# Peer-phase weight streaming: one whole-unit DMA per buffer instead of two half-unit DMAs, with the second expert table re-laid on the host into packed units

A Trainium2 kernel in raw Bass, reviewed for correctness before it was run.

## The reference

~~~python
import jax, jax.numpy as jnp
from jax import lax
import numpy as np
D_MODEL = 2048
BATCH = 1
SEQ = 512
DEPTH = 1
D_PLE = 256
RMS_EPS = 1e-6
POOL_WINDOWS = (2, 4, 8, 16)
N_POOL_GROUPS = 4
POOL_GROUP_DIM = 128
D_POOL = N_POOL_GROUPS * POOL_GROUP_DIM
N_HEADS = 12
QK_NOPE_DIM = 128
QK_ROPE_DIM = 64
QK_HEAD_DIM = QK_NOPE_DIM + QK_ROPE_DIM
V_HEAD_DIM = 128
Q_LORA_RANK = 512
KV_LORA_RANK = 512
D_ATTN = N_HEADS * V_HEAD_DIM
ROPE_THETA = 10000.0
Q_BLOCK = 128
D_MIX = D_POOL + D_ATTN
D_IN = D_POOL + Q_LORA_RANK + KV_LORA_RANK + QK_ROPE_DIM
PEER_HEADS = 8
PEER_N_KEYS = 128
PEER_N_EXPERTS = PEER_N_KEYS * PEER_N_KEYS
PEER_TOPK = 16
PEER_HALF_DIM = 128
PEER_QUERY_DIM = 2 * PEER_HALF_DIM
PEER_TOKEN_CHUNK = 128
PEER_V_SCALE = 0.5
kernel_name = "hymba_pool_mla_peer_block"
def rmsnorm(x, g):
    xf = x.astype(jnp.float32)
    y = xf * lax.rsqrt(jnp.mean(xf * xf, axis=-1, keepdims=True) + RMS_EPS)
    return (y * g.astype(jnp.float32)).astype(x.dtype)
def rope_tables(positions):
    inv_freq = ROPE_THETA ** (-jnp.arange(0, QK_ROPE_DIM, 2, dtype=jnp.float32) / QK_ROPE_DIM)
    ang = positions.astype(jnp.float32)[..., None] * inv_freq
    return jnp.cos(ang), jnp.sin(ang)
def apply_rope(x, cos, sin):
    half = x.shape[-1] // 2
    x1, x2 = x[..., :half], x[..., half:]
    c = cos.astype(x.dtype)
    s = sin.astype(x.dtype)
    return jnp.concatenate([x1 * c - x2 * s, x2 * c + x1 * s], axis=-1)
def pool_mixer(xp, pool_w, pool_scale):
    b, s, _ = xp.shape
    xg = xp.astype(jnp.float32).reshape(b, s, N_POOL_GROUPS, POOL_GROUP_DIM)
    csum = jnp.cumsum(xg, axis=1)
    t = jnp.arange(s)
    outs = []
    for gi, w in enumerate(POOL_WINDOWS):
        c = csum[:, :, gi]
        lag = jnp.pad(c[:, :s - w], ((0, 0), (w, 0), (0, 0)))
        cnt = jnp.minimum(t + 1, w).astype(jnp.float32)[None, :, None]
        outs.append((c - lag) / cnt - xg[:, :, gi])
    pooled = jnp.stack(outs, axis=2).astype(xp.dtype)
    mixed = jnp.einsum('bsgc,gcd->bsgd', pooled, pool_w).reshape(b, s, D_POOL)
    return mixed * pool_scale
def mla_attention(q_c, kv_c, k_r, q_norm_g, w_uq, kv_norm_g, w_ukv, cos, sin):
    b, s, _ = q_c.shape
    q = (rmsnorm(q_c, q_norm_g) @ w_uq).reshape(b, s, N_HEADS, QK_HEAD_DIM)
    q_nope = q[..., :QK_NOPE_DIM]
    q_rope = apply_rope(q[..., QK_NOPE_DIM:], cos[:, :, None], sin[:, :, None])
    kv = (rmsnorm(kv_c, kv_norm_g) @ w_ukv).reshape(b, s, N_HEADS, QK_NOPE_DIM + V_HEAD_DIM)
    k_nope = kv[..., :QK_NOPE_DIM]
    v = kv[..., QK_NOPE_DIM:]
    k_rope = apply_rope(k_r, cos, sin)
    scale = QK_HEAD_DIM ** -0.5
    outs = []
    for qb in range(s // Q_BLOCK):
        q0 = qb * Q_BLOCK
        kend = q0 + Q_BLOCK
        sc = (jnp.einsum('bqhd,bkhd->bhqk', q_nope[:, q0:kend], k_nope[:, :kend])
              + jnp.einsum('bqhr,bkr->bhqk', q_rope[:, q0:kend], k_rope[:, :kend]))
        sc = sc.astype(jnp.float32) * scale
        causal = jnp.arange(kend)[None, :] <= (q0 + jnp.arange(Q_BLOCK))[:, None]
        sc = jnp.where(causal, sc, jnp.float32(-1e30))
        pr = jax.nn.softmax(sc, axis=-1).astype(v.dtype)
        outs.append(jnp.einsum('bhqk,bkhd->bqhd', pr, v[:, :kend]))
    o = jnp.concatenate(outs, axis=1)
    return o.reshape(b, s, D_ATTN)
def peer_ffn(xn, wq, sub_keys, u, v):
    b, s, d = xn.shape
    t = b * s
    xt = xn.reshape(t, d)
    q = (xt @ wq).reshape(t, PEER_HEADS, 2, PEER_HALF_DIM)
    sc = jnp.einsum('thpc,hpnc->thpn', q, sub_keys).astype(jnp.float32)
    top_v, top_i = lax.top_k(sc, PEER_TOPK)
    kk = PEER_TOPK * PEER_TOPK
    cand_v = (top_v[:, :, 0, :, None] + top_v[:, :, 1, None, :]).reshape(t, PEER_HEADS, kk)
    cand_id = (top_i[:, :, 0, :, None] * PEER_N_KEYS + top_i[:, :, 1, None, :]).reshape(t, PEER_HEADS, kk)
    best_v, best_pos = lax.top_k(cand_v, PEER_TOPK)
    expert = jnp.take_along_axis(cand_id, best_pos, axis=-1)
    gate = jax.nn.softmax(best_v, axis=-1).astype(xn.dtype)
    n_chunks = t // PEER_TOKEN_CHUNK
    def chunk_fn(args):
        xc, ec, gc = args
        hc = jnp.einsum('cd,chkd->chk', xc, u[ec])
        ac = gc * jax.nn.gelu(hc)
        return jnp.einsum('chk,chkd->cd', ac, v[ec])
    out = lax.map(chunk_fn, (
        xt.reshape(n_chunks, PEER_TOKEN_CHUNK, d),
        expert.reshape(n_chunks, PEER_TOKEN_CHUNK, PEER_HEADS, PEER_TOPK),
        gate.reshape(n_chunks, PEER_TOKEN_CHUNK, PEER_HEADS, PEER_TOPK)))
    return out.reshape(b, s, d)
def setup_inputs(seed: int = 0) -> dict:
    key = jax.random.key(seed)
    ks = jax.random.split(key, 24)
    f32 = jnp.float32
    nrm = lambda k, shape, sc: jax.random.normal(k, shape, f32) * sc
    gain = lambda k, shape: 1.0 + 0.02 * jax.random.normal(k, shape, f32)
    L = DEPTH
    return {
        "x": jax.random.normal(ks[0], (BATCH, SEQ, D_MODEL), f32),
        "p": jax.random.normal(ks[1], (DEPTH, BATCH, SEQ, D_PLE), f32),
        "positions": jnp.broadcast_to(jnp.arange(SEQ, dtype=jnp.int32), (BATCH, SEQ)),
        "mix_norm_g": gain(ks[2], (L, D_MODEL)),
        "w_in": nrm(ks[3], (L, D_MODEL, D_IN), D_MODEL ** -0.5),
        "pool_w": nrm(ks[4], (L, N_POOL_GROUPS, POOL_GROUP_DIM, POOL_GROUP_DIM), POOL_GROUP_DIM ** -0.5),
        "pool_scale": gain(ks[5], (L, D_POOL)),
        "q_norm_g": gain(ks[6], (L, Q_LORA_RANK)),
        "w_uq": nrm(ks[7], (L, Q_LORA_RANK, N_HEADS * QK_HEAD_DIM), Q_LORA_RANK ** -0.5),
        "kv_norm_g": gain(ks[8], (L, KV_LORA_RANK)),
        "w_ukv": nrm(ks[9], (L, KV_LORA_RANK, N_HEADS * (QK_NOPE_DIM + V_HEAD_DIM)), KV_LORA_RANK ** -0.5),
        "w_o": nrm(ks[10], (L, D_MIX, D_MODEL), D_MIX ** -0.5),
        "ffn_norm_g": gain(ks[11], (L, D_MODEL)),
        "peer_wq": nrm(ks[12], (L, D_MODEL, PEER_HEADS * PEER_QUERY_DIM), D_MODEL ** -0.5),
        "peer_sub_keys": nrm(ks[13], (L, PEER_HEADS, 2, PEER_N_KEYS, PEER_HALF_DIM), PEER_HALF_DIM ** -0.5),
        "peer_u": nrm(ks[14], (L, PEER_N_EXPERTS, D_MODEL), D_MODEL ** -0.5),
        "peer_v": nrm(ks[15], (L, PEER_N_EXPERTS, D_MODEL), PEER_V_SCALE),
        "ple_norm_g": gain(ks[16], (L, D_MODEL)),
        "ple_w_gate": nrm(ks[17], (L, D_MODEL, D_MODEL), D_MODEL ** -0.5),
        "ple_w_proj": nrm(ks[18], (L, D_PLE, D_MODEL), D_PLE ** -0.5),
        "final_norm_g": gain(ks[19], (D_MODEL,)),
    }
def reference(x, p, positions, mix_norm_g, w_in, pool_w, pool_scale, q_norm_g, w_uq,
              kv_norm_g, w_ukv, w_o, ffn_norm_g, peer_wq, peer_sub_keys, peer_u, peer_v,
              ple_norm_g, ple_w_gate, ple_w_proj, final_norm_g):
    cos, sin = rope_tables(positions)
    h = x
    o1 = D_POOL
    o2 = o1 + Q_LORA_RANK
    o3 = o2 + KV_LORA_RANK
    for i in range(DEPTH):
        z = rmsnorm(h, mix_norm_g[i]) @ w_in[i]
        y_pool = pool_mixer(z[..., :o1], pool_w[i], pool_scale[i])
        y_attn = mla_attention(z[..., o1:o2], z[..., o2:o3], z[..., o3:],
                               q_norm_g[i], w_uq[i], kv_norm_g[i], w_ukv[i], cos, sin)
        h = h + jnp.concatenate([y_pool, y_attn], axis=-1) @ w_o[i]
        h = h + peer_ffn(rmsnorm(h, ffn_norm_g[i]), peer_wq[i], peer_sub_keys[i], peer_u[i], peer_v[i])
        gate = jax.nn.sigmoid(rmsnorm(h, ple_norm_g[i]) @ ple_w_gate[i])
        h = h + gate * (p[i] @ ple_w_proj[i])
    return rmsnorm(h, final_norm_g)
_drawn_inputs = setup_inputs
def setup_inputs(seed=0):
    import zlib
    import numpy as np
    out = dict(_drawn_inputs(seed))
    spreads = {}
    factors = {'pool_scale': 18.488,
     'q_norm_g': 5.738,
     'kv_norm_g': 4.477,
     'ple_norm_g': 64.0,
     'final_norm_g': 8.472,
     'ffn_norm_g': 5.907}
    for name, (base, spread) in spreads.items():
        noise = np.random.default_rng([zlib.crc32(name.encode()), seed]).standard_normal(out[name].shape)
        drawn = base * np.exp(spread * noise) if base else spread * noise
        out[name] = __import__('jax').numpy.asarray(drawn.astype(out[name].dtype))
    for name, factor in factors.items():
        out[name] = (out[name] * factor).astype(out[name].dtype)
    return out
~~~

## The kernel before

This version passed the check below.

Parts that the change does not touch are left out, as marked.

~~~python
from contextlib import ExitStack
import concourse.bass as bass
import numpy as np
from concourse import mybir
F32 = mybir.dt.float32
F32R = mybir.dt.float32r
BF16 = mybir.dt.bfloat16
U32 = mybir.dt.uint32
I32 = mybir.dt.int32
ALU = mybir.AluOpType
ACT = mybir.ActivationFunctionType
AX = mybir.AxisListType
P = 128
T = 512
D = 2048
DC = D // P
TC = T // P
EPS = 1e-6
HEADS = 12
LC = 512 // P
QK = 192
SCALE = QK ** -0.5
WINDOWS = (2, 4, 8, 16)
PH = 8
TOPK = 16
NK = 128
HK = PH * TOPK
TD = 352
TCD = TD // P + 1
TK = 32
D_PLE = 256
U_IN = 0
N_IN = 13
U_HEAD0 = U_IN + N_IN
HEAD_HALF = 6
U_V = U_HEAD0 + 1
N_V = HEADS // 4
U_HEAD = U_V + N_V - 1
U_WO = U_HEAD + HEADS
U_WQ = U_WO + DC
GROUP = 4
N_GROUPS = NK // GROUP
U_ALONE = U_WQ + 2 * PH + 2 * (PH - 1)
ALONE = 12
U_BLOCK = U_ALONE + ALONE
PAIRS = 4
PLAIN = ALONE - PAIRS
U_PEER = U_WQ + 2 * PH + N_GROUPS
PER_GROUP = 7
N_PEER = PER_GROUP * N_GROUPS
U_PROJ = U_PEER + N_PEER
U_AHEAD = U_PEER + 1 + PER_GROUP
N_AHEAD = U_PROJ - U_AHEAD
U_GATE = U_PROJ + 2
C_IDENT, C_IOTA, C_MASK, C_DUP = 0, 128, 256, 384
C_GAIN = 512
G_MIX, G_FFN, G_PLE, G_FIN, G_Q, G_KV, G_POOL = (C_GAIN + o for o in (0, 16, 32, 48, 64, 68, 72))
N_GAIN = 76
TB = 32
N_TB = TD // TB
PUT_TB = P // TB
ONE_TB = N_TB - PUT_TB
OH = 8
N_OH = ONE_TB * TB // OH
RUN = 4
ROWS = HK
EARLY = 16
PER_G = 10
ROWS_B = TK
ALL_ROWS = ROWS + ROWS_B
G_DOT = (ALL_ROWS - EARLY) // PER_G
def build_block(nc, x_t, p_t, positions, gains, consts, rope_cols, pool_inv, w_in, pool_w, w_head, w_v,
                w_o, w_q, keys, u_t, u_rows, v, w_proj, w_gate, out_t):
    ctx = ExitStack()
    with ctx:
        base = (nc.sbuf_base + 63) // 64 * 64
        h_dram = nc.dram_tensor("spilled_scores", (N_GROUPS, P, TD), F32, kind="Internal").ap()
        g_dram = nc.dram_tensor("gate_matrix", (N_TB, P, NK, TB), F32, kind="Internal").ap()
        def at(name, offset, shape, dtype=F32):
            return nc.alloc_sbuf_tensor_at(name, shape, dtype, offset=base + offset)
        K = 1024
        raw = [at(f"raw{s}", 4 * K * s, [P, 8, P]) for s in range(2)]
        w_hi = [at(f"w_hi{s}", (8 + 8 * s) * K, [P, 16, P], F32R) for s in range(2)]
        w_lo = [at(f"w_lo{s}", (24 + 8 * s) * K, [P, 16, P], F32R) for s in range(2)]
        h_at, one, two, rest = 40 * K, 72 * K, 136 * K, 200 * K
        h = at("h", h_at, [P, DC, T])
        x1_hi = at("x1_hi", one, [P, DC, T], F32R)
        v_all = at("v_all", one, [P, DC, T])
        x1_lo = at("x1_lo", one + 32 * K, [P, DC, T], F32R)
        x2_hi = at("x2_hi", two, [P, DC, T], F32R)
        x2_lo = at("x2_lo", two + 32 * K, [P, DC, T], F32R)
        w_hi.append(x2_hi[:, :, TD:TD + P])
        w_lo.append(x2_lo[:, :, TD:TD + P])
        ident = at("ident", rest, [P, P])
        iota = at("iota", rest + 512, [P, P])
        ones = at("ones", rest + K, [P, P])
        ident_b = at("ident_b", rest + K + 512, [P, P], BF16)
        mask_b = at("mask_b", rest + K + 768, [P, P], BF16)
        gain = at("gain", rest + 2 * K, [P, N_GAIN])
        rope_c = at("rope_c", rest + 2 * K + 320, [P, 3])
        p_inv = at("p_inv", rest + 2 * K + 352, [P, 4, 16])
# ... lines 102 to 104 left out
        rinv = at("rinv", rest + 3 * K, [P, T])
        table = at("table", rest + 5 * K, [P, T])
        acc = table
        x_rows = at("x_rows", rest + 7 * K, [P, D])
        zeros = x_rows
# ... lines 110 to 169 left out
        one_ij = [at(f"one_ij{i}", one + 9856 + 4 * K * i, [P, 2 * OH, NK // RUN, RUN], BF16) for i in range(2)]
        one_g = [at(f"one_g{i}", one + 9856 + 8 * K + 6 * K * i, [P, 3 * OH, NK // RUN, RUN], BF16) for i in range(2)]
        iota_b = at("iota_b", one + 9856 + 20 * K, [P, NK // RUN, RUN], BF16)
        g_blk = [at(f"g_blk{i}", one + (30 + 16 * i) * K, [P, NK, TB]) for i in range(2)]
        h_out = at("h_out", one + 62 * K, [P, TD])
        H = TD * 4
        a_hi = [at(f"a_hi{i}", one + H * i, [P, TD], F32R) for i in range(5)]
        a_lo = [at(f"a_lo{i}", one + H * (5 + i), [P, TD], F32R) for i in range(5)]
        g_tile = [at(f"g_tile{i}", one + 10 * H + 4 * H * i, [P, N_TB, GROUP, TB]) for i in range(2)]
        h_s = at("h_s", one + 18 * H, [P, TD])
        h_g = at("h_g", one + 19 * H, [P, TD])
        h_a = at("h_a", one + 20 * H, [P, TD])
        h_pre = [at(f"h_pre{i}", one + (21 + i) * H, [P, TD]) for i in range(2)]
        row_acc = x_rows
        x_rows_b = at("x_rows_b", one + 32 * K - 256, [P, D])
        row_acc_b = x_rows_b
        stage_b = [at("stage_b0", rest + 5 * K, [P, 4, P]), at("stage_b1", one + 60 * K, [P, 4, P])]
        raw_b = [at(f"raw_b{s}", one + (56 + 4 * s) * K - 256, [P, 8, P]) for s in range(2)]
        row = [at(f"row{i}", o, [P, D]) for i, o in enumerate((8 * K, 24 * K, one + 40 * K - 256, one + 48 * K - 256))]
        pt = at("pt", one + 40 * K - 256, [P, 2, T])
        pt_hi = at("pt_hi", one + 44 * K - 256, [P, 2, T], F32R)
        pt_lo = at("pt_lo", one + 48 * K - 256, [P, 2, T], F32R)
        sq_h = [at(f"sq_h{i}", one + (52 + 2 * i) * K - 256, [P, T]) for i in range(2)]
        proj = at("proj", one, [P, DC, T])
        g_pre = at("g_pre", one + 56 * K, [P, T])
        g_sig = at("g_sig", one + 58 * K, [P, T])
        g_mul = at("g_mul", one + 60 * K, [P, T])
        bank = [ctx.enter_context(nc.psum_tensor(f"bank{i}", [P, T], F32)) for i in range(8)]
        def sem(name):
            return ctx.enter_context(nc.semaphore(name))
        raw_loaded = [sem(f"raw_loaded{s}") for s in range(2)]
        raw_ahead = [[sem(f"raw_ahead{x}{s}") for s in range(2)] for x in range(2)]
        hi_ready = sem("hi_ready")
        lo_ready = sem("lo_ready")
        weights_used = sem("weights_used")
        const_in = sem("const_in")
        small_in = sem("small_in")
        x_in = [sem(f"x_in{i}") for i in range(4)]
        consts_done = sem("consts_done")
        x1_hi_ready = sem("x1_hi_ready")
        x1_ready = sem("x1_ready")
        sq_ready = sem("sq_ready")
        x_added = sem("x_added")
        win_step = sem("win_step")
        rope_step = sem("rope_step")
        rope_sin = sem("rope_sin")
        stat_sum, stat_var, stat_std, stat_inv = (sem(f"stat_{n}") for n in ("sum", "var", "std", "inv"))
        in_out = sem("in_out")
        lat_sq = sem("lat_sq")
        lat_norm = sem("lat_norm")
# ... lines 220 to 292 left out
        PER_TOPK = 22
        ROPE_STEPS = 11
        ACC = DC + 1
        def a_slot(m, par):
            return m if m or not par else GROUP
        def head_block(j):
            return j if j < HEAD_HALF else j - HEAD_HALF + 8
# ... lines 300 to 302 left out
            return tensor[:, bass.ds(n, 1), :].rearrange("p a t -> p (a t)")
        def row_loads(k):
            return k // 2 + 1 if k < EARLY else (k - EARLY) // 4 + 1 + (EARLY // 2 if k % 4 < 2 else 0)
        def a_places(g):
            return (0, 1, 2, 3, 4, 5, 6, 8) if g < 2 else (0, 1, 2, 3, 4, 6, 7, 9)
        def b_places(g):
            return (7, 9, 10, 11) if g < 2 else (5, 8)
        def first_place(g):
            return EARLY + 12 * g if g < 2 else EARLY + 4 + PER_G * g
        def peer_unit(g, k):
            return g * PER_GROUP + U_PEER + 1 + k
        def peer_slot(k, par):
            return (U_PEER + 1 + k + par) % 2
        def ahead_buffer(k, par):
            return (7 * par + k + 1) % 2
        def ahead_loaded(g, k, par):
            return 56 * g + (8 * (k - ahead_buffer(k, par)) - 40)
        raw_two = (raw_b, raw)
        U_SPARE, U_HOME = U_ALONE + 2, peer_unit(N_GROUPS - 1, 0)
        def place(u, slot, rows=False):
            if slot == 0 and (U_SPARE <= u < U_HOME if isinstance(u, int) else rows):
                return 2
            return slot
        def spilled(n):
            return n * GROUP + GROUP - 1
        block = ctx.enter_context(nc.Block())
        @block.sync
        def _(sp):
            def load_unit(u, halves, parts=(0, 1)):
                for s in parts:
                    if not isinstance(u, int) or u > 0:
                        sp.wait_ge(lo_ready, 2 * u - 1 + s)
                    dst, src = halves(s)
                    sp.dma_start(dst, src).then_inc(raw_loaded[s], 16)
            def load_peer(g, k, par, halves, first=False):
                if first:
                    return load_unit(peer_unit(g, k), halves(raw))
                x = ahead_buffer(k, par)
                for s in range(2):
                    sp.wait_ge(lo_ready, 2 * peer_unit(g, k) - 3 + s)
                    dst, src = halves(raw_two[x])(s)
                    sp.dma_start(dst, src).then_inc(raw_ahead[x][s], 16)
            def packed(w, n, raw=raw):
                return lambda s: (raw[s][:, :, :], w[n, :, 8 * s:8 * s + 8, :])
            def v_part(g, quarter, raw=raw):
                vr = v.rearrange("(g m e) (q c) -> g q e m c", g=N_GROUPS, m=GROUP, q=4)
                return lambda s: (raw[s][:, :, :].rearrange("p (m c) e -> p m (c e)", m=2),
                                  vr[g, quarter, :, 2 * s:2 * s + 2, :])
            sp.dma_start(gain[:, :], gains).then_inc(small_in, 16)
            for i in range(4):
                if i < 2:
                    load_unit(0, packed(w_in, 0), parts=(i,))
                sp.dma_start(h[:, 4 * i:4 * i + 4, :], x_t[:, 4 * i:4 * i + 4, :]).then_inc(x_in[i], 16)
            sp.dma_start(ident[:, :], consts[:, C_IDENT:C_IDENT + P]).then_inc(const_in, 16)
            sp.dma_start(iota[:, :], consts[:, C_IOTA:C_IOTA + P]).then_inc(const_in, 16)
            sp.dma_start(mask_f[:, :], consts[:, C_MASK:C_MASK + P]).then_inc(const_in, 16)
            sp.dma_start(dup[:, :], consts[:, C_DUP:C_DUP + P]).then_inc(const_in, 16)
            sp.dma_start(rope_c[:, :], rope_cols).then_inc(const_in, 16)
            sp.dma_start(p_inv[:, :, :], pool_inv).then_inc(const_in, 16)
            sp.dma_start(pool_wt[:, :, :], pool_w).then_inc(const_in, 16)
            sp.dma_start(pos_i[:, :], positions.to_broadcast([P, T])).then_inc(const_in, 16)
            with sp.Fori(1, N_IN) as n:
                load_unit(n, packed(w_in, n))
            def head_w(n):
                return lambda s: (raw[s][:, 0:HEAD_HALF, :], w_head[n, :, HEAD_HALF * s:HEAD_HALF * (s + 1), :])
            load_unit(U_HEAD0, head_w(0))
            for n in range(N_V):
                load_unit(U_V + n, packed(w_v, n))
            load_unit(U_HEAD + 1, head_w(1))
            sp.wait_ge(pool_mixed, 4)
            for i in range(4):
                sp.dma_start(h[:, 4 * i:4 * i + 4, :], x_t[:, 4 * i:4 * i + 4, :]).then_inc(x_again, 16)
            sp.wait_ge(zeros_made, 1)
            for n in range(2, HEADS):
                load_unit(n + U_HEAD, head_w(n))
                if n - 2 < 2 * PUT_TB:
                    b, half = divmod(n - 2, 2)
                    sp.dma_start(g_dram[b, :, 64 * half:64 * half + 64, :],
                                 zeros[:, :].rearrange("p (i t) -> p i t", t=TB)).then_inc(zeros_stored, 16)
            with sp.Fori(0, DC) as n:
                load_unit(n + U_WO, packed(w_o, n))
            load_unit(U_WQ, packed(w_q, 0))
            sp.wait_ge(weights_used, U_WQ)
            sp.dma_start(k_all[:, :, :], keys).then_inc(keys_in, 16)
            load_unit(U_WQ + 1, packed(w_q, 1))
            with sp.Fori(1, PH) as i:
                for k in range(2):
                    load_unit(4 * i + U_WQ - 2 + 2 * k, packed(w_q, 2 * i + k))
                    load_unit(4 * i + U_WQ - 1 + 2 * k, packed(u_t, spilled(2 * i - 2 + k)))
            def load_alone(e):
                load_unit(U_ALONE + e, packed(u_t, spilled(2 * (PH - 1) + e) if U_ALONE + e < U_PEER else U_ALONE + e - U_PEER))
            for e in range(PLAIN + 2):
                load_alone(e)
# ... lines 396 to 404 left out
                    load_alone(PLAIN + 2 * b + 2)
                    load_alone(PLAIN + 2 * b + 3)
                else:
                    load_alone(ALONE + b + 2)
                store_block(b, b % 2)
            for s in range(2):
                sp.wait_ge(g_stored[s], 16 * (ONE_TB // 2))
            sp.wait_ge(g_first, 16)
            sp.wait_ge(gates_put, 16 * TOPK * PH)
            sp.wait_ge(spill_stored, 16 * N_GROUPS)
            def load_g(g, par):
                sp.dma_start(g_tile[par][:, :, :, :],
                             g_dram[:, :, bass.ds(g * GROUP, GROUP), :].rearrange("b j i t -> j b i t")
                             ).then_inc(g_in[par], 16)
                sp.dma_start(h_pre[par][:, :], h_dram[g]).then_inc(h_in[par], 16)
            def peer_group(g, par, first=False, last=False):
                if not first:
                    for m in range(1, GROUP - 1):
                        load_peer(g, m - 1, par, lambda b: packed(u_t, g * GROUP + m, b))
                if first:
                    load_peer(g, 2, par, lambda b: packed(u_t, (g + 1) * GROUP, b), first=True)
                    load_g(g + 1, 1 - par)
                elif not last:
                    sp.wait_ge(e_gated, GROUP * g)
                    load_g(g + 1, 1 - par)
                    load_peer(g, 2, par, lambda b: packed(u_t, (g + 1) * GROUP, b))
                for q in range(4):
                    load_peer(g, 3 + q - (1 if last else 0), par, lambda b: v_part(g, q, b), first=first)
            load_g(0, 0)
            peer_group(0, 0, first=True)
            sp.wait_ge(g_stored[0], 16 * ((ONE_TB + 1) // 2))
            sp.wait_ge(stage_b_used, 4)
            peer_group(1, 1)
            with sp.Fori(1, N_GROUPS // 2 - 1) as g2:
                peer_group(2 * g2, 0)
                peer_group(2 * g2 + 1, 1)
            peer_group(N_GROUPS - 2, 0)
            sp.wait_ge(row_done, 2 * ALL_ROWS)
            sp.dma_start(pt[:, :, :], p_t).then_inc(p_in, 16)
            peer_group(N_GROUPS - 1, 1, last=True)
            for n in range(2):
                load_unit(U_PROJ + n, packed(w_proj, n))
            with sp.Fori(0, DC) as n:
                load_unit(n + U_GATE, packed(w_gate, n))
            for i in range(DC // 2):
                sp.wait_ge(fin_ready, 2 * i + 2)
                sp.dma_start(out_t[:, 2 * i:2 * i + 2, :], proj[:, 2 * i:2 * i + 2, :]).then_inc(out_stored, 16)
            sp.wait_ge(out_stored, 16 * (DC // 2))
        @block.tensor
        def _(pe):
            def passes(out, blk, slot, m_hi, m_lo, first, last):
                pe.matmul(out, w_hi[slot][:, blk, :], m_hi, start=first, stop=False)
                pe.matmul(out, w_hi[slot][:, blk, :], m_lo, start=False, stop=False)
                return pe.matmul(out, w_lo[slot][:, blk, :], m_hi, start=False, stop=last)
            def half_in(u, s):
                pe.wait_ge(lo_ready, 2 * u + 1 + s)
            def unit(u, slot, out, x_hi, x_lo, before=None, quarter_done=None):
                for b in range(16):
# ... lines 463 to 471 left out
            def all_x1(tensor):
                return lambda b: tensor[:, b, :]
            def dense_x2(tensor):
                return lambda b: tensor[:, b, 0:TD]
            def unit_x1(u, slot, k, **more):
                unit(u, slot, bank[k][:, :], all_x1(x1_hi), all_x1(x1_lo), **more)
# ... lines 478 to 481 left out
            def in_unit(u, slot):
# ... lines 483 to 486 left out
                unit_x1(u, slot, slot)
            def x_sum(quarter):
                if quarter == 1:
                    pe.wait_ge(x_added, 2)
                    pe.matmul(bank[7][:, :], ones[:, :], x_acc[0][:, :], start=True, stop=False)
                    pe.matmul(bank[7][:, :], ones[:, :], x_acc[1][:, :], start=False, stop=True).then_inc(stat_sum, 1)
            unit_x1(0, 0, 0, before=lambda b: pe.wait_ge(x1_ready, b + 1))
            unit_x1(1, 1, 1)
            unit_x1(2, 0, 2, quarter_done=x_sum)
# ... lines 496 to 521 left out
            def scores(hd):
                pe.wait_ge(act_proj, 2 * hd + 2)
                pe.wait_ge(dve_proj, hd + 1)
                for t in range(TC):
                    n = (t + 1) * P
                    ts = slice(t * P, n)
                    out = bank[2 + t]
                    pe.matmul(out[:, 0:n], q_n[:, ts], k_n[:, 0:n], start=True, stop=False)
                    pe.matmul(out[:, 0:n], q_r[:, ts], key_r[:, 0:n], start=False, stop=False)
                    pe.matmul(out[:, ts], ident_b[:, :], mask_b[:, :], start=False, stop=True)\
                      .then_inc(scores_done, 1)
            def turn_probs(hd, t):
# ... lines 534 to 571 left out
            def values(n):
                slot = (U_V + n) % 2
                for t in range(TC):
# ... lines 575 to 580 left out
                    for c in range(LC):
# ... lines 582 to 584 left out
                        lo_c = w_lo[slot][:, 4 * c:4 * c + 4, :].rearrange("p h d -> p (h d)")
                        pe.matmul(out, l_hi[1][:, c, ts], hi_c, start=(c == 0), stop=False)
                        pe.matmul(out, l_hi[1][:, c, ts], lo_c, start=False, stop=False)
                        mm = pe.matmul(out, l_lo[1][:, c, ts], hi_c, start=False, stop=(c == LC - 1))
# ... lines 589 to 691 left out
            for e in range(6, PLAIN):
                alone(e)
            def g_group(q, s, first=False):
                pe.wait_ge(oh_g, q + 1)
                for half in range(2):
# ... lines 697 to 707 left out
            def g_pair(b):
                for j in range(2):
                    def half_done(quarter):
                        if quarter % 2:
                            e = 2 * j + quarter // 2
                            g_group(b * (TB // OH) + e, e % 2, first=b == 0 and e == 0)
                    e = PLAIN + 2 * b + j
# ... lines 715 to 718 left out
            def groups(b):
                return lambda e: g_group(b * (TB // OH) + e, e % 2)
            def turn_acc(i):
                if i >= 2:
# ... lines 723 to 738 left out
            def first_product(u, slot, b, scaled):
                if scaled is not None:
                    pe.wait_ge(e_scaled, scaled)
                unit_dense(u, slot, b)
            def second_product(g, par, q, u, slot, first=False):
                if q == 0:
                    pe.wait_ge(e_ready, GROUP * g + GROUP)
                half_in(u, 0)
                half_in(u, 1)
                for c in range(4):
                    if not (first and q == 0):
                        pe.wait_ge(v_added, 16 * g + 4 * q - 3 + c)
                    for m in range(GROUP):
                        a = a_slot(m, par)
                        mm = passes(bank[2 + c][:, 0:TD], 4 * m + c, slot, a_hi[a][:, :], a_lo[a][:, :],
                                    m == 0, m == GROUP - 1)
                    mm.then_inc(v_done if c < 3 else weights_used, 1)
            def peer_group(g, par, first=False, last=False, turn=False):
                for k, scaled in enumerate((g * GROUP, g * GROUP + 1, g * GROUP + 3)[:2 if last else 3]):
                    first_product(peer_unit(g, k), peer_slot(k, par), (1 + k + par) % 2,
                                  scaled=None if first and k == 0 else scaled)
                    if first and k != 1:
# ... lines 761 to 769 left out
                for q in range(4):
                    k = 3 + q - (1 if last else 0)
                    second_product(g, par, q, peer_unit(g, k), place(peer_unit(g, k), peer_slot(k, par), rows=True), first)
            peer_group(0, 0, first=True)
            peer_group(1, 1)
            with pe.Fori(1, N_GROUPS // 2 - 1) as g2:
                peer_group(2 * g2, 0)
                peer_group(2 * g2 + 1, 1)
            peer_group(N_GROUPS - 2, 0, turn=True)
            peer_group(N_GROUPS - 1, 1, last=True)
            pe.wait_ge(p_ready, 2)
            for n in range(DC):
# ... lines 782 to 786 left out
                elif 2 <= n < 6:
                    pe.wait_ge(v_added, 16 * N_GROUPS - 5 + n)
                for c in range(2):
                    mm = passes(bank[n % 8][:, :], b + c, u % 2, pt_hi[:, c, :], pt_lo[:, c, :], c == 0, c == 1)
# ... lines 791 to 806 left out
        def _(act):
            def hi(u, slot, halves=(0, 1), n=8, ahead=0):
                slot = place(u, slot)
                for s in halves:
                    act.wait_ge(raw_loaded[s], 16 * u + (16 - 16 * ahead))
                    if s == 0 and not (isinstance(u, int) and u < 2):
                        act.wait_ge(weights_used, u - 1)
                    act.activation(w_hi[slot][:, 8 * s:8 * s + n, :], raw[s][:, 0:n, :], ACT.Copy)\
                       .then_inc(hi_ready, 1)
            def hi_peer(g, k, par, halves=(0, 1), first=False):
                u, slot = peer_unit(g, k), peer_slot(k, par)
                if first:
                    return hi(u, slot, halves)
                slot = place(u, slot, rows=True)
                if isinstance(u, int) and U_HOME <= u < U_HOME + 2:
                    act.wait_ge(row_done, 2 * ALL_ROWS)
                x = ahead_buffer(k, par)
                for s in halves:
                    act.wait_ge(raw_ahead[x][s], ahead_loaded(g, k, par))
                    if s == 0:
                        act.wait_ge(weights_used, u - 1)
                    act.activation(w_hi[slot][:, 8 * s:8 * s + 8, :], raw_two[x][s][:, :, :], ACT.Copy).then_inc(hi_ready, 1)
            def alone():
                act.wait_ge(small_in, 16)
            def std(k, buf):
                act.wait_ge(stat_var, k + 1)
                act.activation(buf[:, :], buf[:, :], ACT.Sqrt).then_inc(stat_std, 1)
            act.wait_ge(small_in, 16)
            for i in range(4):
                if i < 2:
                    hi(0, 0, halves=(i,))
                act.wait_ge(x_in[i], 16)
                for c in range(4 * i, 4 * i + 4):
                    act.activation(x1_hi[:, c, :], h[:, c, :], ACT.Copy, scale=gain[:, c:c + 1])\
                       .then_inc(x1_hi_ready, 1)
            hi(1, 1)
            for c in range(DC):
                if c == 12:
                    hi(2, 0)
# ... lines 846 to 850 left out
            act.wait_ge(rope_step, ROPE_STEPS)
            act.activation(table[:, :], ang[:, :], ACT.Sin).then_inc(rope_sin, 1)
            def latent_sq(i):
                act.wait_ge(in_out, 4 * i + 4)
# ... lines 855 to 1045 left out
            def g_pair(b):
# ... lines 1047 to 1057 left out
                g_evict(b, s, 3)
            def g_block(b, last=False):
                s, e = b % 2, ALONE + b
                g_free(b)
# ... lines 1062 to 1090 left out
            def third_hi(c):
                act.wait_ge(v_added, 16 * (N_GROUPS - 1) + c + 1)
                act.wait_ge(acc_added, 5)
                act.activation(x2_hi[:, c, :], h[:, c, :], ACT.Copy,
# ... lines 1095 to 1097 left out
                act.activation(sq_h[c % 2][:, :], h[:, c, :], ACT.Square).then_inc(h3_sq, 1)
            def peer_group(g, par, first=False, last=False):
                p = g * GROUP + 1
                def between(k, j, a):
# ... lines 1102 to 1185 left out
        def _(dve):
            def lo(u, slot, halves=(0, 1), n=8):
                slot = place(u, slot)
                for s in halves:
                    dve.wait_ge(hi_ready, 2 * u + s + 1)
                    dve.tensor_tensor(w_lo[slot][:, 8 * s:8 * s + n, :], raw[s][:, 0:n, :],
                                      w_hi[slot][:, 8 * s:8 * s + n, :].bitcast(F32), ALU.subtract)\
                       .then_inc(lo_ready, 1)
            def lo_peer(g, k, par, halves=(0, 1), first=False):
                u, slot = peer_unit(g, k), peer_slot(k, par)
                if first:
# ... lines 1197 to 1199 left out
                for s in halves:
                    dve.wait_ge(hi_ready, 2 * u + s + 1)
                    dve.tensor_tensor(w_lo[slot][:, 8 * s:8 * s + 8, :], raw_two[x][s][:, :, :],
                                      w_hi[slot][:, 8 * s:8 * s + 8, :].bitcast(F32), ALU.subtract).then_inc(lo_ready, 1)
            def inverse(k, buf, n):
                dve.wait_ge(stat_sum, k + 1)
# ... lines 1206 to 1282 left out
            dve.wait_ge(rope_sin, 1)
            dve.tensor_tensor(key_p[:, :], z[:, 8, :], table[:, :], ALU.mult).then_inc(key_turned, 1)
            lo(11, 1)
            latent(1)
# ... lines 1287 to 1373 left out
            def step_by_step(done):
                k = [0]
                def step(ins, max_next=False):
                    k[0] += 1
                    ins.then_inc(topk_step, 1)
# ... lines 1379 to 1386 left out
            LOWEST = -3.0e38
            def top16(step, values, index, src, cut, n):
                for t in range(TC):
                    ins = dve.max(values[:, t, 0:8], src[:, t, 0:n])
# ... lines 1391 to 1484 left out
            def column(tensor, k):
                return tensor[:, k:k + 1] if isinstance(k, int) else tensor[:, bass.ds(k, 1)]
            def row_dot(k, b, loads, part_b=False):
                dve.wait_ge(row_in[b], 16 * loads)
                dve.scalar_tensor_tensor(row[b][:, :], row[b][:, :], 1.0, (x_rows_b if part_b else x_rows)[:, :],
                                         ALU.mult, ALU.mult,
                                         accum_out=column(dots_b if part_b else dots, k)).then_inc(row_done, 1)
            def row_mix(k, b, loads, before, part_b=False):
                to = row_acc_b if part_b else row_acc
                dve.wait_ge(row_in[b], 16 * loads)
# ... lines 1495 to 1573 left out
            def add_acc_b():
                dve.wait_ge(acc_turned, 5)
                hc = h[:, :, TD:TD + TK]
                dve.tensor_tensor(hc, bank[6][:, :].rearrange("p (c k) -> p c k", k=TK), hc, ALU.add).then_inc(acc_added, 1)
            def peer_group(g, g2, par, first=False, last=False, rows=lambda n: None, turn=False):
                p = g * GROUP + 1
                more = g < 2 if isinstance(g, int) else False
# ... lines 1581 to 1629 left out
                def add_v(q, c):
                    if c < 3:
                        dve.wait_ge(v_done, 12 * g + 3 * q + c + 1)
                    else:
                        dve.wait_ge(weights_used, peer_unit(g, 3 + q - (1 if last else 0)) + 1)
                    hc = h[:, 4 * q + c, 0:TD]
                    dve.tensor_tensor(hc, bank[2 + c][:, 0:TD], hc, ALU.add).then_inc(v_added, 1)
# ... lines 1637 to 1741 left out
            def gate_out(n, k, more=True):
# ... lines 1743 to 1750 left out
                acc_add(2, n, 2 + k, end_sq)
            gate_out(0, 0, more=False)
            with dve.Fori(0, (DC - 2) // 2) as i:
                gate_out(2 * i + 1, 1)
                gate_out(2 * i + 2, 0)
            gate_out(DC - 1, 1, more=False)
            inverse(5, rinv, D)
            for c in range(DC):
# ... lines 1759 to 1762 left out
        def _(pool):
# ... lines 1764 to 1769 left out
            for g, w in enumerate(WINDOWS):
                if g:
                    pool.wait_ge(pooled, g)
                pool.wait_ge(in_out, 10 + g)
                src, i = z[:, 9 + g, :], 0
                for e in range(g + 1):
                    s = 2 ** e
                    win_do(pool.tensor_tensor(win[i][:, s:T], src[:, s:T], src[:, 0:T - s], ALU.add))
                    win_do(pool.tensor_copy(win[i][:, 0:s], src[:, 0:s]))
                    src, i = win[i][:, :], 1 - i
                win_do(pool.tensor_scalar(win[i][:, w:T], src[:, w:T], 1.0 / w, None, ALU.mult))
                win_do(pool.tensor_tensor(win[i][:, 0:w], src[:, 0:w], p_inv[:, g, 0:w], ALU.mult))
                pool.tensor_tensor(z[:, 9 + g, :], win[i][:, :], z[:, 9 + g, :], ALU.subtract).then_inc(pooled, 1)
            def copy_v(hd, k):
# ... lines 1784 to 1792 left out
            def put_gate_of(hd, k):
# ... lines 1794 to 1797 left out
                pool.indirect_dma_start(g_dram.rearrange("b j i t -> (b j i t)").unsqueeze(1),
                                        bass.IndirectOffsetOnAxis(ap=cell[:, hd, k:k + 1], axis=0),
                                        put_gate[:, hd, k:k + 1], None, compute_op=ALU.add)\
                    .then_inc(gates_put, 16)
            def load_row(n, index=None, table=None):
                b = n % 2 if n < EARLY else n % 4
                if n < EARLY + 2:
# ... lines 1805 to 1811 left out
                if index is None:
                    index, table = expert[:, n // TOPK, n % TOPK:n % TOPK + 1], u_rows
                pool.indirect_dma_start(row[b][:, :], None, table, bass.IndirectOffsetOnAxis(ap=index, axis=0))\
                    .then_inc(row_in[b], 16)
            def load_group(g, a_from, b_from, table, start=0):
                for n in range(start, 12 if g < 2 else 10):
                    if n in a_places(g):
                        k = a_from + a_places(g).index(n)
                        index = expert[:, k // TOPK, k % TOPK:k % TOPK + 1]
                    else:
                        k = b_from + b_places(g).index(n)
                        index = expert_b[:, k:k + 1]
                    load_row(first_place(g) + n, index, table)
            pool.wait_ge(zeros_stored, 16 * 2 * PUT_TB)
            for hd in range(PH - 1):
# ... lines 1827 to 1843 left out
            for g in range(G_DOT):
                load_group(g, EARLY + 8 * g, 4 * g if g < 2 else 4 + 2 * g, u_rows, start=0 if g else 2)
            for g in range(G_DOT, N_GROUPS - 2):
                load_group(g, 8 * (g - G_DOT), 2 * (g - G_DOT), v)
            for c in range(DC):
# ... lines 1849 to 1851 left out
def _units(w, rows, cols):
    return np.ascontiguousarray(w.reshape(rows, P, cols, P).transpose(2, 1, 0, 3))
def _columns(g):
    return np.asarray(g).reshape(-1, P).T
def _constants():
    c = np.zeros((P, 4 * P), np.float32)
# ... lines 1858 to 1863 left out
def _rope_columns():
    freq = np.float32(10000.0) ** (-np.arange(0, 64, 2, dtype=np.float32) / np.float32(64))
    phase = np.repeat(np.array([np.pi / 2, np.pi / 2, np.pi, 0.0]), 32)
    return np.stack([np.tile(freq, 4), phase, np.arange(P) // TB * float(P * NK * TB) + np.arange(P) % TB], 1).astype(np.float32)
# ... lines 1868 to 1870 left out
def kernel(x, p, positions, mix_norm_g, w_in, pool_w, pool_scale, q_norm_g, w_uq, kv_norm_g, w_ukv, w_o,
           ffn_norm_g, peer_wq, peer_sub_keys, peer_u, peer_v, ple_norm_g, ple_w_gate, ple_w_proj, final_norm_g):
    import concourse.bacc as bacc
    from concourse.bass_utils import run_bass_kernel_spmd
# ... lines 1875 to 1877 left out
    w = np.concatenate([w[:, 512:1536], w[:, 1536:1600][:, turn], w[:, 0:512]], 1)
    uq = a(w_uq)[0].reshape(LC, P, HEADS, QK)
    ukv = a(w_ukv)[0].reshape(LC, P, HEADS, 2 * P)
    head = np.concatenate([uq[..., :P], uq[..., P:][..., turn], ukv[..., :P]], 0)
    arrays = {
        "x_t": a(x)[0].T.reshape(DC, P, T).transpose(1, 0, 2),
        "p_t": a(p)[0, 0].T.reshape(2, P, T).transpose(1, 0, 2),
        "positions": a(positions),
        "gains": np.concatenate([_columns(g) for g in (mix_norm_g, ffn_norm_g, ple_norm_g, final_norm_g, q_norm_g,
                                                       kv_norm_g, pool_scale)], 1),
        "consts": _constants(),
        "rope_cols": _rope_columns(),
        "pool_inv": _pool_inverse(),
        "w_in": _units(w, DC, N_IN),
        "pool_w": a(pool_w)[0].transpose(1, 0, 2),
        "w_head": head.transpose(2, 1, 0, 3),
        "w_v": ukv[..., P:].reshape(LC, P, N_V, 4, P).transpose(2, 1, 0, 3, 4).reshape(N_V, P, 16, P),
        "w_o": _units(a(w_o)[0], DC, DC),
        "w_q": _units(a(peer_wq)[0], DC, DC),
        "keys": a(peer_sub_keys)[0].reshape(2 * PH, NK, P).transpose(2, 0, 1),
        "u_t": a(peer_u)[0].reshape(NK, NK, DC, P).transpose(0, 3, 2, 1),
        "u_rows": a(peer_u)[0],
        "v": a(peer_v)[0],
        "w_proj": a(ple_w_proj)[0].reshape(2, P, 2, 8, P).transpose(2, 1, 3, 0, 4).reshape(2, P, 16, P),
        "w_gate": _units(a(ple_w_gate)[0], DC, DC),
    }
    arrays = {n: np.ascontiguousarray(v) for n, v in arrays.items()}
    nc = bacc.Bacc("TRN2", target_bir_lowering=False, num_devices=1, dynamic_dma_scratch_size=4096)
    aps = {n: nc.dram_tensor(f"in_{n}", v.shape, mybir.dt.from_np(v.dtype), kind="ExternalInput").ap()
           for n, v in arrays.items()}
    out = nc.dram_tensor("out_t", (P, DC, T), F32, kind="ExternalOutput").ap()
    build_block(nc, **aps, out_t=out)
    got = run_bass_kernel_spmd(nc, [{f"in_{n}": v for n, v in arrays.items()}], core_ids=[0])
    return got.results[0]["out_t"].transpose(2, 1, 0).reshape(1, T, D)
~~~

## The change

The expert phase streams 1 MiB weight units through two raw buffers. Each unit now arrives in one contiguous DMA of 8 KiB per partition instead of two 4 KiB halves, with one semaphore per buffer. The host also lays `peer_v` out as `v_t`, in the packed unit order that `u_t` already has, so a `v` unit is no longer gathered in 2 KiB runs. The aim is fewer, larger transfers and fewer waits on the sync queue, with the arithmetic unchanged.

~~~diff
--- before.py
+++ after.py
@@ -69,9 +69,9 @@
 ROWS_B = TK
 ALL_ROWS = ROWS + ROWS_B
 G_DOT = (ALL_ROWS - EARLY) // PER_G
 def build_block(nc, x_t, p_t, positions, gains, consts, rope_cols, pool_inv, w_in, pool_w, w_head, w_v,
-                w_o, w_q, keys, u_t, u_rows, v, w_proj, w_gate, out_t):
+                w_o, w_q, keys, u_t, u_rows, v_t, v, w_proj, w_gate, out_t):
     ctx = ExitStack()
     with ctx:
         base = (nc.sbuf_base + 63) // 64 * 64
         h_dram = nc.dram_tensor("spilled_scores", (N_GROUPS, P, TD), F32, kind="Internal").ap()
@@ -79,8 +79,9 @@
         def at(name, offset, shape, dtype=F32):
             return nc.alloc_sbuf_tensor_at(name, shape, dtype, offset=base + offset)
         K = 1024
         raw = [at(f"raw{s}", 4 * K * s, [P, 8, P]) for s in range(2)]
+        raw_whole = at("raw_whole", 0, [P, 16, P])
         w_hi = [at(f"w_hi{s}", (8 + 8 * s) * K, [P, 16, P], F32R) for s in range(2)]
         w_lo = [at(f"w_lo{s}", (24 + 8 * s) * K, [P, 16, P], F32R) for s in range(2)]
         h_at, one, two, rest = 40 * K, 72 * K, 136 * K, 200 * K
         h = at("h", h_at, [P, DC, T])
@@ -184,8 +185,9 @@
         x_rows_b = at("x_rows_b", one + 32 * K - 256, [P, D])
         row_acc_b = x_rows_b
         stage_b = [at("stage_b0", rest + 5 * K, [P, 4, P]), at("stage_b1", one + 60 * K, [P, 4, P])]
         raw_b = [at(f"raw_b{s}", one + (56 + 4 * s) * K - 256, [P, 8, P]) for s in range(2)]
+        raw_b_whole = at("raw_b_whole", one + 56 * K - 256, [P, 16, P])
         row = [at(f"row{i}", o, [P, D]) for i, o in enumerate((8 * K, 24 * K, one + 40 * K - 256, one + 48 * K - 256))]
         pt = at("pt", one + 40 * K - 256, [P, 2, T])
         pt_hi = at("pt_hi", one + 44 * K - 256, [P, 2, T], F32R)
         pt_lo = at("pt_lo", one + 48 * K - 256, [P, 2, T], F32R)
@@ -197,9 +199,9 @@
         bank = [ctx.enter_context(nc.psum_tensor(f"bank{i}", [P, T], F32)) for i in range(8)]
         def sem(name):
             return ctx.enter_context(nc.semaphore(name))
         raw_loaded = [sem(f"raw_loaded{s}") for s in range(2)]
-        raw_ahead = [[sem(f"raw_ahead{x}{s}") for s in range(2)] for x in range(2)]
+        raw_ahead = [sem(f"raw_ahead{x}") for x in range(2)]
         hi_ready = sem("hi_ready")
         lo_ready = sem("lo_ready")
         weights_used = sem("weights_used")
         const_in = sem("const_in")
@@ -317,8 +319,9 @@
             return (7 * par + k + 1) % 2
         def ahead_loaded(g, k, par):
             return 56 * g + (8 * (k - ahead_buffer(k, par)) - 40)
         raw_two = (raw_b, raw)
+        whole_two = (raw_b_whole, raw_whole)
         U_SPARE, U_HOME = U_ALONE + 2, peer_unit(N_GROUPS - 1, 0)
         def place(u, slot, rows=False):
             if slot == 0 and (U_SPARE <= u < U_HOME if isinstance(u, int) else rows):
                 return 2
@@ -333,22 +336,16 @@
                     if not isinstance(u, int) or u > 0:
                         sp.wait_ge(lo_ready, 2 * u - 1 + s)
                     dst, src = halves(s)
                     sp.dma_start(dst, src).then_inc(raw_loaded[s], 16)
-            def load_peer(g, k, par, halves, first=False):
+            def load_peer(g, k, par, table, n, first=False):
                 if first:
-                    return load_unit(peer_unit(g, k), halves(raw))
+                    return load_unit(peer_unit(g, k), packed(table, n))
                 x = ahead_buffer(k, par)
-                for s in range(2):
-                    sp.wait_ge(lo_ready, 2 * peer_unit(g, k) - 3 + s)
-                    dst, src = halves(raw_two[x])(s)
-                    sp.dma_start(dst, src).then_inc(raw_ahead[x][s], 16)
-            def packed(w, n, raw=raw):
+                sp.wait_ge(lo_ready, 2 * peer_unit(g, k) - 2)
+                sp.dma_start(whole_two[x][:, :, :], table[n, :, :, :]).then_inc(raw_ahead[x], 16)
+            def packed(w, n):
                 return lambda s: (raw[s][:, :, :], w[n, :, 8 * s:8 * s + 8, :])
-            def v_part(g, quarter, raw=raw):
-                vr = v.rearrange("(g m e) (q c) -> g q e m c", g=N_GROUPS, m=GROUP, q=4)
-                return lambda s: (raw[s][:, :, :].rearrange("p (m c) e -> p m (c e)", m=2),
-                                  vr[g, quarter, :, 2 * s:2 * s + 2, :])
             sp.dma_start(gain[:, :], gains).then_inc(small_in, 16)
             for i in range(4):
                 if i < 2:
                     load_unit(0, packed(w_in, 0), parts=(i,))
@@ -419,18 +416,18 @@
                 sp.dma_start(h_pre[par][:, :], h_dram[g]).then_inc(h_in[par], 16)
             def peer_group(g, par, first=False, last=False):
                 if not first:
                     for m in range(1, GROUP - 1):
-                        load_peer(g, m - 1, par, lambda b: packed(u_t, g * GROUP + m, b))
+                        load_peer(g, m - 1, par, u_t, g * GROUP + m)
                 if first:
-                    load_peer(g, 2, par, lambda b: packed(u_t, (g + 1) * GROUP, b), first=True)
+                    load_peer(g, 2, par, u_t, (g + 1) * GROUP, first=True)
                     load_g(g + 1, 1 - par)
                 elif not last:
                     sp.wait_ge(e_gated, GROUP * g)
                     load_g(g + 1, 1 - par)
-                    load_peer(g, 2, par, lambda b: packed(u_t, (g + 1) * GROUP, b))
+                    load_peer(g, 2, par, u_t, (g + 1) * GROUP)
                 for q in range(4):
-                    load_peer(g, 3 + q - (1 if last else 0), par, lambda b: v_part(g, q, b), first=first)
+                    load_peer(g, 3 + q - (1 if last else 0), par, v_t, g * 4 + q, first=first)
             load_g(0, 0)
             peer_group(0, 0, first=True)
             sp.wait_ge(g_stored[0], 16 * ((ONE_TB + 1) // 2))
             sp.wait_ge(stage_b_used, 4)
@@ -821,10 +818,10 @@
                 if isinstance(u, int) and U_HOME <= u < U_HOME + 2:
                     act.wait_ge(row_done, 2 * ALL_ROWS)
                 x = ahead_buffer(k, par)
                 for s in halves:
-                    act.wait_ge(raw_ahead[x][s], ahead_loaded(g, k, par))
                     if s == 0:
+                        act.wait_ge(raw_ahead[x], ahead_loaded(g, k, par))
                         act.wait_ge(weights_used, u - 1)
                     act.activation(w_hi[slot][:, 8 * s:8 * s + 8, :], raw_two[x][s][:, :, :], ACT.Copy).then_inc(hi_ready, 1)
             def alone():
                 act.wait_ge(small_in, 16)
@@ -1896,8 +1893,9 @@
         "w_q": _units(a(peer_wq)[0], DC, DC),
         "keys": a(peer_sub_keys)[0].reshape(2 * PH, NK, P).transpose(2, 0, 1),
         "u_t": a(peer_u)[0].reshape(NK, NK, DC, P).transpose(0, 3, 2, 1),
         "u_rows": a(peer_u)[0],
+        "v_t": a(peer_v)[0].reshape(N_GROUPS, GROUP, P, 4, 4 * P).transpose(0, 3, 2, 1, 4).reshape(4 * N_GROUPS, P, 16, P),
         "v": a(peer_v)[0],
         "w_proj": a(ple_w_proj)[0].reshape(2, P, 2, 8, P).transpose(2, 1, 3, 0, 4).reshape(2, P, 16, P),
         "w_gate": _units(a(ple_w_gate)[0], DC, DC),
     }
~~~

## The check

The check is the build for the chip, then a run in the instruction-level simulator with its race detector on. The run must end, and the outputs must be finite and agree with the reference within bounds. The ways it can end:

A. it passes
B. a data race: two accesses to the same memory (SBUF, PSUM or DRAM) that nothing orders, a PSUM bank conflict among them
C. a semaphore race: a wait that different increments can meet, or an increment or clear that is not ordered with a wait and can change what the wait sees
D. deadlock or hang: instructions wait on each other for ever, whether the build finds the cycle, the simulator stops, or the run times out
E. NaN or inf turns up in an output or on the way
F. wrong values: finite, but they differ from the reference by more than the check allows
G. a read of memory that was never written or still holds another tile's data, or an access out of bounds
H. the build refuses the kernel: no space, an operand or instruction that the hardware rules do not allow, or a check of the builder such as low-precision accumulation
I. the chip stops the program with an error

## The review, before the run

**Aliased views.** `raw0` and `raw1` lie at 0 and 4 KiB, 4 KiB each, and `raw_whole` spans 0 to 8 KiB. `raw_b0` and `raw_b1` lie at one+56K-256 and one+60K-256, and `raw_b_whole` covers exactly those 8 KiB. `raw_two = (raw_b, raw)` and `whole_two = (raw_b_whole, raw_whole)` have the same order. Overlapping allocations are already routine here, for example `row0` over `w_hi0`.

**Overwriting a raw buffer.** The load of unit u waits `lo_ready >= 2u-2`, which is 2(u-2)+2, so both halves of unit u-2 have been subtracted. The old waits were 2u-3 and 2u-2, and the stronger one is kept. ACT's reads of that unit precede DVE's through `hi_ready`, so both readers are ordered before the DMA.

**Entry into the ring.** `U_PEER` is 92, so the first ahead unit is 100, on `raw_b`, and it waits for 198. Unit 101 goes to `raw` and waits for 200. That covers both halves of unit 99, the last group-0 unit, which came through `load_unit`. Older tenants of the `raw_b` range that appear in the shown code include `g_blk1`, `stage_b1` and `h_out`. The `g_stored`, `stage_b_used` and `spill_stored` waits that cover them still precede the first load.

**Exit.** Group 31 loads k=0 to 5, units 310 to 315. `U_PROJ` is 316, and its `load_unit` waits for unit 315's halves.

**Arrival of the data.** ACT now waits for `raw_ahead[x]` only at `s == 0`. Half 1 follows half 0 on the same engine, and the single DMA carries both. A split call `halves=(1,)` is safe if half 0 came earlier. The `hi_ready` numbering and the existing `weights_used` wait at `s == 0` already require that. DVE reaches either half through `hi_ready`.

**Counts.** Each buffer gets one 16-increment per unit, as each half semaphore did.
- Group 1, k=0: buffer 0, 56+0-40 = 16.
- Group 1, k=1: buffer 1, 16.
- Group 1, k=6: buffer 0, 64, its fourth load.
- Group 2, k=0: buffer 1, 112-8-40 = 64, its fourth load after k=1, 3, 5.
- Group 2, k=1: buffer 0, 80, its fifth.

Two DMAs never share a semaphore in flight. The next load of a buffer waits for `lo_ready`, which follows ACT's wait on the previous one.

**Deadlock.** The only new delay on the sync queue is that half 0 of unit u waits for the second half of unit u-2. Its consumer, `hi_peer` half 0, already waits `weights_used >= u-1`, which requires PE to have used unit u-2. Later SP work was already behind the 2u-2 wait. No new cycle appears.

**Layout of `v_t`.** The reshape is (g, m, e, q, 512). The transpose gives (g, q, e, m, 512), and the final reshape gives unit 4g+q, partition e, block 4m+c. PE reads `passes(..., 4 * m + c, ...)`. The old `v_part` put m = 2s, 2s+1 into half s, which is the same block 4m+c. Group 0 uses `packed(v_t, q)` in halves and gets the same data. The largest loop index is 29*4+3 = 119, and the last group reaches 127 of 128 units.

**Build.** Source `table[n, :, :, :]` and destination are both [128, 16, 128] fp32. The `keys` load already uses that shape and size. `v_t` is in both the signature and `arrays`, and `v` stays for the row gathers. HBM grows by 128 MiB, and the semaphore count falls by two. By the Trainium skill's "DMA: Bandwidth & Descriptors", 128 partitions spread over 16 engines with few descriptors each, far below the 65,535 limit.

**Numerics.** The same fp32 bits enter the same hi/lo split and the same matmul order. No new region is read unwritten.

**Least trust.** The single ACT wait at `s == 0` deserves the least trust, because the interleaved calls inside ACT's `peer_group` are among the left-out lines. A stray use of `raw_ahead[x][s]` in a left-out line would break the build, but every shown use has been converted.

Chances: A 0.93, B 0.02, C 0.01, D 0.01, E 0.003, F 0.01, G 0.005, H 0.01, I 0.002.

Forecast: A

## The result

The version read memory that it had not written, or went out of bounds.

~~~text
RuntimeError: Attempt to read data for sbuf tensor raw_b0_180 (id: 137) accessed memory that's potentially conflicting with
  - raw_b_whole_182 (line 80, 
~~~

## The repair

A later version passed the same check. Against the failing version:

~~~diff
--- before.py
+++ after.py
@@ -73,20 +73,20 @@
                 w_o, w_q, keys, u_t, u_rows, v_t, v, w_proj, w_gate, out_t):
     ctx = ExitStack()
     with ctx:
         base = (nc.sbuf_base + 63) // 64 * 64
         h_dram = nc.dram_tensor("spilled_scores", (N_GROUPS, P, TD), F32, kind="Internal").ap()
         g_dram = nc.dram_tensor("gate_matrix", (N_TB, P, NK, TB), F32, kind="Internal").ap()
         def at(name, offset, shape, dtype=F32):
             return nc.alloc_sbuf_tensor_at(name, shape, dtype, offset=base + offset)
         K = 1024
-        raw = [at(f"raw{s}", 4 * K * s, [P, 8, P]) for s in range(2)]
         raw_whole = at("raw_whole", 0, [P, 16, P])
+        raw = [raw_whole[:, 8 * s:8 * s + 8, :] for s in range(2)]
         w_hi = [at(f"w_hi{s}", (8 + 8 * s) * K, [P, 16, P], F32R) for s in range(2)]
         w_lo = [at(f"w_lo{s}", (24 + 8 * s) * K, [P, 16, P], F32R) for s in range(2)]
         h_at, one, two, rest = 40 * K, 72 * K, 136 * K, 200 * K
         h = at("h", h_at, [P, DC, T])
         x1_hi = at("x1_hi", one, [P, DC, T], F32R)
         v_all = at("v_all", one, [P, DC, T])
         x1_lo = at("x1_lo", one + 32 * K, [P, DC, T], F32R)
         x2_hi = at("x2_hi", two, [P, DC, T], F32R)
         x2_lo = at("x2_lo", two + 32 * K, [P, DC, T], F32R)
@@ -179,20 +179,20 @@
         g_tile = [at(f"g_tile{i}", one + 10 * H + 4 * H * i, [P, N_TB, GROUP, TB]) for i in range(2)]
         h_s = at("h_s", one + 18 * H, [P, TD])
         h_g = at("h_g", one + 19 * H, [P, TD])
         h_a = at("h_a", one + 20 * H, [P, TD])
         h_pre = [at(f"h_pre{i}", one + (21 + i) * H, [P, TD]) for i in range(2)]
         row_acc = x_rows
         x_rows_b = at("x_rows_b", one + 32 * K - 256, [P, D])
         row_acc_b = x_rows_b
         stage_b = [at("stage_b0", rest + 5 * K, [P, 4, P]), at("stage_b1", one + 60 * K, [P, 4, P])]
-        raw_b = [at(f"raw_b{s}", one + (56 + 4 * s) * K - 256, [P, 8, P]) for s in range(2)]
         raw_b_whole = at("raw_b_whole", one + 56 * K - 256, [P, 16, P])
+        raw_b = [raw_b_whole[:, 8 * s:8 * s + 8, :] for s in range(2)]
         row = [at(f"row{i}", o, [P, D]) for i, o in enumerate((8 * K, 24 * K, one + 40 * K - 256, one + 48 * K - 256))]
         pt = at("pt", one + 40 * K - 256, [P, 2, T])
         pt_hi = at("pt_hi", one + 44 * K - 256, [P, 2, T], F32R)
         pt_lo = at("pt_lo", one + 48 * K - 256, [P, 2, T], F32R)
         sq_h = [at(f"sq_h{i}", one + (52 + 2 * i) * K - 256, [P, T]) for i in range(2)]
         proj = at("proj", one, [P, DC, T])
         g_pre = at("g_pre", one + 56 * K, [P, T])
         g_sig = at("g_sig", one + 58 * K, [P, T])
         g_mul = at("g_mul", one + 60 * K, [P, T])
~~~

## Which parts matter

Each of these was run through the same check:

- only the part of the repair at lines 82 to 84 (from `raw = [at(f"raw{s}", 4 * K * s, [P, 8, P]) for s in range(2)]`) of the failing version: read memory that it had not written, or went out of bounds, as before
- only the part of the repair at lines 188 to 190 (from `raw_b = [at(f"raw_b{s}", one + (56 + 4 * s) * K - 256, [P, 8, P]) for `) of the failing version: read memory that it had not written, or went out of bounds ("RuntimeError: Attempt to read data for sbuf tensor raw0_49 (id: 6) accessed memory that's potentially conflicting with /   - raw_whole_51 (line 80, ")

## Why

**The fault.** The change gives the same SBUF bytes two separate allocations. It then writes through one and reads through the other.

- `raw = [at(f"raw{s}", 4 * K * s, [P, 8, P]) ...]` covers bytes 0 to 8 KiB as two tensors. `raw_whole = at("raw_whole", 0, [P, 16, P])` allocates those 8 KiB again.
- `raw_b` covers one+56K-256 to one+64K-256 as two tensors. `raw_b_whole = at("raw_b_whole", one + 56 * K - 256, [P, 16, P])` allocates that range again.

The sync queue fills `whole_two[x][:, :, :]`. ScalarE reads `raw_two[x][s][:, :, :]` in `hi_peer`, and VectorE reads it again in `lo_peer`. The simulator checks a read against the tensor it names, and here the last writer of those bytes was a different tensor.

**Order of events.** Group 0 runs with `first=True`. It goes through `load_unit(..., packed(table, n))`, which writes `raw[s]`, and `hi`, which reads `raw[s]`, so it is consistent.

The first whole-unit load is group 1, k=0, par=1, where `ahead_buffer` is (7+0+1) % 2 = 0. The DMA writes `raw_b_whole`. The first consumer in dependency order is ScalarE's half 0, which reads `raw_two[0][0]`, that is `raw_b0`. VectorE waits on `hi_ready` behind it. This matches the message, which names a read of `raw_b0_180` conflicting with `raw_b_whole_182`. Line 80, which it cites, is the `return nc.alloc_sbuf_tensor_at(...)` inside `at`.

Group 1, k=1 uses buffer (7+1+1) % 2 = 1. It writes `raw_whole` and reads `raw0`.

**The repair.** Each place keeps one allocation, and the halves become slices of it: `raw = [raw_whole[:, 8 * s:8 * s + 8, :] ...]` and `raw_b = [raw_b_whole[:, 8 * s:8 * s + 8, :] ...]`. Half s starts s * (8*128*4) bytes, that is s * 4 KiB, into the whole, at the same address as before. Writer and reader now name one tensor.

The runs of parts show that both pairs are needed. With only the `raw` pair repaired the check fails as before. With only the `raw_b` pair repaired the run gets past that buffer and stops at `raw0_49` against `raw_whole`, as the order above predicts.

No address, DMA, wait or layout changes between the failing and the passing version. The repair corrects what the program declares about its memory and does not alter the data movement. The `v_t` layout, the single semaphore per buffer, the `lo_ready` wait of 2u-2 and ScalarE's wait at `s == 0` are unchanged in the version that passes, so they are not at fault.

**Not settled.** The tool text is cut off, so the refused instruction and its unit are inferred from the order of events. `raw0` had earlier been written under its own name and `raw_b0`, in the lines shown, had not. Reads of both were refused in the same words, but the evidence does not say whether the checker reaches the refusal in the same way in the two situations.

## On a chip

The code gives no reason to expect harm on a chip: both names resolve to the same SBUF addresses, and the waits on `raw_ahead[x]` and `lo_ready` order the DMA with its readers. The Trainium skill's page "DMA: Bandwidth & Descriptors" says the data has landed once the full semaphore increment has arrived. No hardware run is shown, so this rests on the code, that page and the passing simulator run of the same addresses and waits.

## The review in hindsight

The review missed the fault in its first paragraph. It compared the byte ranges correctly and then closed the matter with "Overlapping allocations are already routine here, for example `row0` over `w_hi0`." It assumed without checking that the old overlaps and the new one are the same kind.

They are not. In the shown code `row[b]` is written by the gather into `row[b]` and read as `row[b]`, and `w_hi` is written and read as `w_hi`. Each tenant of the bytes fills them under its own name before reading them. The new code is the only one shown where data written under one allocation, `whole_two[x]`, is meant to be read under another, `raw_two[x][s]`.

The kernel's own habit pointed the same way. Where one storage needs two names for shared use, it takes a slice or rebinds the handle, as in `w_hi.append(x2_hi[:, :, TD:TD + P])` and `row_acc = x_rows`. The later line "No new region is read unwritten" judged by address, where the checker judged by tensor.

The counts, the layout of `v_t` and the ordering of the waits were worked out correctly, and the repaired version passes with all of them unchanged. The doubt placed on left-out uses of `raw_ahead` was not where the failure came from.

## What to carry to other kernels

When a change adds a second allocation over bytes already allocated, list the writer and the reader of each name. Reusing the bytes for new data under a new name passed here, but handing data from one allocation to another was refused even though the addresses agreed and waits ordered the accesses. To move a buffer whole and consume it in parts, allocate it once and slice it. If several buffers have the same double declaration, repair them all, because the first error hides the next.
